# A change to a kernel

A Trainium2 kernel in Tile. Each change is traced through the code before it is run; then its result is given, and at the end why.

## The inputs

From the reference program:

~~~python
D_MODEL = 1024
BATCH = 1
SEQ = 512
DEPTH = 2
N_MIXERS = 4
RMS_EPS = 1e-6
LN_EPS = 1e-5
SSD_EXPAND = 2
SSD_D_INNER = SSD_EXPAND * D_MODEL
SSD_HEAD_DIM = 64
SSD_N_HEADS = SSD_D_INNER // SSD_HEAD_DIM
SSD_N_GROUPS = 8
SSD_HEADS_PER_GROUP = SSD_N_HEADS // SSD_N_GROUPS
SSD_D_STATE = 128
SSD_CONV = 4
SSD_CHUNK = 128
SSD_BC_DIM = SSD_N_GROUPS * SSD_D_STATE
SSD_CONV_DIM = SSD_D_INNER + 2 * SSD_BC_DIM
SSD_IN_DIM = SSD_D_INNER + SSD_CONV_DIM + SSD_N_HEADS
CONF_WIDTH = D_MODEL
CONF_KERNEL = 31
LRU_WIDTH = 1280
LRU_BLOCK = 256
LRU_N_BLOCKS = LRU_WIDTH // LRU_BLOCK
LRU_CONV = 4
LRU_C = 8.0
SGU_CHUNK = 128
SGU_FFN = 4 * D_MODEL
SGU_HALF = SGU_FFN // 2
SGU_GROUPS = 8
SGU_GROUP_DIM = SGU_HALF // SGU_GROUPS
FFN_HIDDEN = 2816
FFN_CONV = 3
kernel_name = 'hybrid_interleaved_ssd_conformer_rglru_gmlp'
_first_inputs = setup_inputs
_narrow_inputs = setup_inputs
~~~

The reference program's inputs, by name, type and shape:

~~~text
x: float32 [1, 512, 1024]
norm_mix: float32 [2, 1024]
norm_ffn: float32 [2, 1024]
norm_final: float32 [1024]
a_in_proj: float32 [1, 1024, 6176]
a_conv_w: float32 [1, 4, 4096]
a_conv_b: float32 [1, 4096]
a_dt_bias: float32 [1, 32]
a_log: float32 [1, 32]
a_d_skip: float32 [1, 32]
a_norm: float32 [1, 2048]
a_out_proj: float32 [1, 2048, 1024]
b_pw1_w: float32 [1, 1024, 2048]
b_pw1_b: float32 [1, 2048]
b_dw_w: float32 [1, 31, 1024]
b_dw_b: float32 [1, 1024]
b_ln_g: float32 [1, 1024]
b_ln_b: float32 [1, 1024]
b_pw2_w: float32 [1, 1024, 1024]
b_pw2_b: float32 [1, 1024]
c_in_w: float32 [0, 1024, 2560]
c_in_b: float32 [0, 2560]
c_conv_w: float32 [0, 4, 1280]
c_conv_b: float32 [0, 1280]
c_ga_w: float32 [0, 5, 256, 256]
c_ga_b: float32 [0, 5, 256]
c_gx_w: float32 [0, 5, 256, 256]
c_gx_b: float32 [0, 5, 256]
c_lambda: float32 [0, 1280]
c_out_w: float32 [0, 1280, 1024]
c_out_b: float32 [0, 1024]
d_in_w: float32 [0, 1024, 4096]
d_in_b: float32 [0, 4096]
d_ln_g: float32 [0, 2048]
d_ln_b: float32 [0, 2048]
d_sp_w: float32 [0, 8, 128, 128]
d_sp_b: float32 [0, 8, 128]
d_out_w: float32 [0, 2048, 1024]
d_out_b: float32 [0, 1024]
f_up_w: float32 [2, 1024, 5632]
f_conv_w: float32 [2, 3, 5632]
f_conv_b: float32 [2, 5632]
f_down_w: float32 [2, 2816, 1024]
~~~

## The kernel

This version passes the check below.

~~~python
from collections import deque
from contextlib import ExitStack, nullcontext
import numpy as np
import concourse.bass as bass
import concourse.tile as tile
from concourse import mybir
from concourse._compat import with_exitstack
F32 = mybir.dt.float32
F32R = mybir.dt.float32r
AF = mybir.ActivationFunctionType
ALU = mybir.AluOpType
PSUM = bass.MemoryType.PSUM
DRAM = bass.MemoryType.DRAM
P = 128
T = 512
D = 1024
KD = D // P
NG = 8
NH = 32
DI = 2048
FH = 2816
NF = FH // P
CK = 31
NCH = 4
RMS_EPS = 1e-6
LN_EPS = 1e-5
PE_J = (4, 4, 4, 4, 4, 4, 4, 5)
FPARTS = ((0, 8), (8, 16), (16, 22))
_COLS = {}
_n = 0
for _name, _w in (
    ("nm0", 8), ("nm1", 8), ("nf0", 8), ("nf1", 8), ("nfin", 8), ("an", 16),
    ("cw", 128), ("cb", 32), ("dsk", 16), ("p1b", 16), ("dw", 248), ("dwb", 8),
    ("lng", 8), ("lnb", 8), ("p2b", 8), ("fw0", 132), ("fb0", 44), ("fw1", 132),
    ("fb1", 44),
):
    _COLS[_name] = _n
    _n += _w
NCOL = _n
KINDS = {"in": KD, "out": DI // P, "up0": KD, "dn0": NF, "pw1": KD, "pw2": KD, "up1": KD, "dn1": NF}
def weight_units():
    seq = []
    def pair(kind, p, k0=0, k1=None):
        k1 = KINDS[kind] if k1 is None else k1
        seq.extend((kind, p, k) for k in range(k0, k1, 2))
    def two(kind, p, k0, k1):
        for k in range(k0, k1, 4):
            for q in (p, p + 1):
                seq.extend((kind, q, kk) for kk in range(k, min(k + 4, k1), 2))
    for g in range(NG):
        pair("in", 3 * g)
        if g == 5:
            for p in range(4):
                pair("out", p, 0, 8)
        pair("in", 3 * g + 1)
        if g != 1:
            pair("in", 3 * max(g - 1, 0) + 2)
    pair("in", 3 * 7 + 2)
    two("out", 0, 8, 16)
    pair("out", 2, 8, 16)
    pair("out", 3, 8, 16)
    def ffn(i):
        for a, b in FPARTS:
            for p in range(a, b):
                pair(f"up{i}", p)
            for p in range(4):
                pair(f"dn{i}", p, a, b)
    ffn(0)
    for p in range(8):
        pair("pw1", p)
    two("pw2", 0, 0, 8)
    pair("pw2", 2)
    pair("pw2", 3)
    ffn(1)
    return seq
class Weights:
    def __init__(self, tc, nc, src, raw, split, look):
        self.tc, self.after = tc, None
        self.nc, self.src, self.raw, self.split, self.look = nc, src, raw, split, look
        self.seq = weight_units()
        self.made = 0
        self.used = 0
        self.ready = deque()
        self.cur = None
        self.split_src = {}
    def _make(self):
        nc = self.nc
        kind, p, k = self.seq[self.made]
        if (kind, p) in self.split_src and k < self.split_src[kind, p][1]:
            pair = []
            for q, name in enumerate(("whi", "wlo")):
                t = self.split.tile([P, 2, 256], F32R, name=name, tag=name)
                nc.sync.dma_start(t.rearrange("p k c -> p (k c)").bitcast(F32), self.split_src[kind, p][0][:, k // 2, q, :])
                pair.append(t)
            self.ready.append(tuple(pair))
            self.made += 1
            return
        if self.cur is None or self.cur[0] != (kind, p) or not self.cur[1] <= k < self.cur[2]:
            n = 1
            while n < (2 if self.made > 1 else 1) and self.made + n < len(self.seq) and self.seq[self.made + n] == (kind, p, k + 2 * n):
                n += 1
            t = self.raw.tile([P, 4, 256], F32, name="wraw", tag="wraw")
            s = self.src[kind][p]
            self.load = nc.sync.dma_start(t[:, 0 : 2 * n, :], s[:, k : k + 2 * n, :])
            self.cur = ((kind, p), k, k + 2 * n, t)
        t = self.cur[3][:, k - self.cur[1] : k - self.cur[1] + 2, :]
        hi = self.split.tile([P, 2, 256], F32R, name="whi", tag="whi")
        lo = self.split.tile([P, 2, 256], F32R, name="wlo", tag="wlo")
        nc.gpsimd.tensor_scalar(hi, t, 1.0, 1.0, op0=ALU.mult, op1=ALU.mult)
        with self.tc.issue_after(self.after) if self.after else nullcontext():
            nc.vector.tensor_tensor(lo, t, hi, op=ALU.subtract)
        self.ready.append((hi, lo))
        self.made += 1
    def fill(self, n):
        while self.made < min(self.used + n, len(self.seq)):
            self._make()
    def get(self, key):
        self.fill(self.look)
        assert self.seq[self.used] == key, (self.seq[self.used], key)
        self.used += 1
        return self.ready.popleft()
@with_exitstack
def trunk(ctx, tc, a, out):
    nc = tc.nc
    pe, act, dve, pool = nc.tensor, nc.scalar, nc.vector, nc.gpsimd
    cst = ctx.enter_context(tc.tile_pool(name="cst", bufs=1))
    wr = ctx.enter_context(tc.tile_pool(name="wr", bufs=3))
    ws = ctx.enter_context(tc.tile_pool(name="ws", bufs=5))
    xp = ctx.enter_context(tc.tile_pool(name="xp", bufs=16))
    ap_ = ctx.enter_context(tc.tile_pool(name="ap", bufs=5))
    hp = ctx.enter_context(tc.tile_pool(name="hp", bufs=1))
    wk = ctx.enter_context(tc.tile_pool(name="wk", bufs=2))
    dr = ctx.enter_context(tc.tile_pool(name="dr", bufs=1, space=DRAM))
    pm = ctx.enter_context(tc.tile_pool(name="pm", bufs=4, space=PSUM))
    pc = ctx.enter_context(tc.tile_pool(name="pc", bufs=4, space=PSUM))
    W = Weights(tc, nc, a, wr, ws, 4)
    def wt(tag, shape=(P, T), bufs=None, dtype=F32):
        return wk.tile(list(shape), dtype, name=tag, tag=tag, **({} if bufs is None else {"bufs": bufs}))
    def u_tile():
        return wt("u", bufs=6)
    def cv_tile():
        return wt("cv", bufs=8)
    def mm_tile():
        return pm.tile([P, T], F32, name="mm", tag="mm")
    def c_tile():
        return pc.tile([P, T], F32, name="pc", tag="pc")
    tiny = cst.tile([P, 1], F32, name="tiny")
    dve.memset(tiny, 1.0)
    act.activation(tiny, tiny, AF.Copy)
    ones = cst.tile([P, P], F32, name="ones")
    dve.memset(ones, 1.0)
    ones_r = cst.tile([P, P], F32R, name="ones_r")
    dve.tensor_copy(ones_r, ones)
    warm = wt("sq", bufs=2)
    dve.memset(warm, 0.0)
    def idle(n, src=None):
        t = mm_tile()
        if src is not None:
            t = t[:, 0 : src.shape[1]]
        for _ in range(n):
            pe.matmul(t, lhsT=ones, rhs=con[:, 0:P].unsqueeze(1).broadcast_to([P, 4, P]) if src is None else src,
                      start=True, stop=True)
    idle(2, warm)
    gains0 = cst.tile([P, KD], F32, name="gains0")
    nc.scalar.dma_start(gains0, a["g0"])
    xin = [cv_tile() for _ in range(KD)]
    nc.sync.dma_start(xin[0], a["x"][0])
    W.fill(1)
    nc.sync.dma_start(xin[1], a["x"][1])
    W.fill(2)
    nc.sync.dma_start(xin[2], a["x"][2])
    nc.sync.dma_start(xin[3], a["x"][3])
    W.fill(3)
    for k in range(4, KD):
        nc.sync.dma_start(xin[k], a["x"][k])
    W.fill(5)
    dtw = cst.tile([P, KD, NH], F32, name="dtw")
    nc.sync.dma_start(dtw, a["dtw"])
    lo_c, hi_c = _COLS["cw"], _COLS["dsk"]
    parc = cst.tile([P, hi_c - lo_c], F32, name="parc")
    nc.sync.dma_start(parc, a["par"][:, lo_c:hi_c])
    con = cst.tile([P, 2 * P + 32], F32, name="con")
    nc.sync.dma_start(con, a["con"])
    dtp = cst.tile([NH, 2], F32, name="dtp")
    nc.sync.dma_start(dtp, a["dtp"])
    par = cst.tile([P, NCOL], F32, name="par")
    nc.sync.dma_start(par, a["par"])
    ident = con[:, 0:P]
    mask = con[:, P : 2 * P]
    mask32 = con[:, 2 * P : 2 * P + 32]
    def col(name, i, n=1):
        c = _COLS[name] + i
        if lo_c <= c < hi_c:
            return parc[:, c - lo_c : c - lo_c + n]
        return par[:, c : c + n]
    zeros = cst.tile([P, 4], F32, name="zeros")
    dve.memset(zeros, 0.0)
    eps_r = cst.tile([P, 1], F32, name="eps_r")
    dve.memset(eps_r, RMS_EPS)
    eps_l = cst.tile([P, 1], F32, name="eps_l")
    dve.memset(eps_l, LN_EPS)
    h = [hp.tile([P, T], F32, name=f"h{i}", tag=f"h{i}") for i in range(KD)]
    def split(hi, lo, src, gain=None):
        if gain is None:
            act.activation(hi, src, AF.Copy)
            dve.tensor_tensor(lo, src, hi, op=ALU.subtract)
        else:
            act.activation(hi, src, AF.Copy, scale=gain)
            dve.scalar_tensor_tensor(lo, in0=src, scalar=gain, in1=hi, op0=ALU.mult, op1=ALU.subtract)
        return hi, lo
    def split_x(src, gain):
        hi = xp.tile([P, T], F32R, name="xs", tag="xs")
        lo = xp.tile([P, T], F32R, name="xs", tag="xs")
        return split(hi, lo, src, gain)
    class Acts(list):
        def add(self, src, gain=None):
            q = len(self) % 2
            if q == 0:
                self.t = ap_.tile([P, 4, T], F32R, name="as", tag="as")
            self.append(split(self.t[:, 2 * q, :], self.t[:, 2 * q + 1, :], src, gain))
        def add_silu(self, src, scale, bias, after=None):
            q = len(self) % 2
            if q == 0:
                self.t = ap_.tile([P, 4, T], F32R, name="as", tag="as")
            hi, lo = self.t[:, 2 * q, :], self.t[:, 2 * q + 1, :]
            rounded = act.activation(hi, src, AF.Silu, scale=scale, bias=bias)
            self.append((hi, lo))
            def rest():
                act.activation(src, src, AF.Silu, scale=scale, bias=bias)
                dve.tensor_tensor(lo, src, hi, op=ALU.subtract)
            if after is None:
                rest()
            return rounded, rest
    class SqSum:
        def __init__(self):
            self.t = None
        def add(self, src):
            if self.t is None:
                self.t = wt("sqs", bufs=1)
                act.activation(self.t, src, AF.Square)
            else:
                s = wt("sq", bufs=2)
                act.activation(s, src, AF.Square)
                self.last = dve.tensor_tensor(self.t, self.t, s, op=ALU.add)
        def rstd(self, n, quick=False):
            ps = c_tile()
            if quick:
                pe.matmul(ps, lhsT=ones, rhs=self.t, start=True, stop=True)
            else:
                hi, lo = wt("sq", bufs=2, dtype=F32R), wt("sq", bufs=2, dtype=F32R)
                split(hi, lo, self.t)
                pe.matmul(ps, lhsT=ones_r, rhs=hi, start=True, stop=False)
                pe.matmul(ps, lhsT=ones_r, rhs=lo, start=False, stop=True)
            r = wt("rstd", bufs=2)
            act.activation(r, ps, AF.Sqrt, bias=eps_r, scale=1.0 / n)
            dve.reciprocal(r, r)
            return r
    def mm_unit(ps, key, xs, k0, k1):
        kind, p, k = key
        whi, wlo = W.get(key)
        for kk in range(2):
            xhi, xlo = xs[k + kk - k0]
            for m in range(2):
                c = slice(m * P, (m + 1) * P)
                pe.matmul(ps[m], lhsT=whi[:, kk, c], rhs=xhi, start=(k + kk == k0), stop=False)
                pe.matmul(ps[m], lhsT=wlo[:, kk, c], rhs=xhi, start=False, stop=False)
                pe.matmul(ps[m], lhsT=whi[:, kk, c], rhs=xlo, start=False, stop=(k + kk == k1 - 1))
    def mm_pair(kind, p, xs, k0=0, k1=None, hooks=None):
        k1 = KINDS[kind] if k1 is None else k1
        ps = [mm_tile(), mm_tile()]
        for i, k in enumerate(range(k0, k1, 2)):
            mm_unit(ps, (kind, p, k), xs, k0, k1)
            if hooks and i in hooks:
                hooks[i]()
        return ps
    def mm_two(kind, p, xs, k0, k1, hooks=None):
        ps = [[mm_tile(), mm_tile()], [mm_tile(), mm_tile()]]
        i = 0
        for k in range(k0, k1, 4):
            for q in range(2):
                for kk in range(k, min(k + 4, k1), 2):
                    mm_unit(ps[q], (kind, p + q, kk), xs, k0, k1)
                    if hooks and i in hooks:
                        hooks[i]()
                    i += 1
        return ps
    def scaled(ps, r):
        us = []
        for q in ps:
            u = u_tile()
            dve.tensor_tensor(u, q, r, op=ALU.mult)
            us.append(u)
        return us
    sq = SqSum()
    xs = []
    dps = c_tile()
    dtg = cst.tile([P, KD, NH], F32, name="dtg")
    dve.tensor_tensor(dtg, dtw, gains0.unsqueeze(2).broadcast_to([P, KD, NH]), op=ALU.mult)
    for k in range(KD):
        xs.append(split_x(xin[k], gains0[:, k : k + 1]))
    for k in range(KD):
        sq.add(xin[k])
    state = {}
    def start_rstd():
        for k in range(KD):
            j = k % 4
            pe.matmul(dps[NH * j : NH * (j + 1), :], lhsT=dtg[:, k, :], rhs=xin[k], start=(k < 4), stop=(k >= 4))
        state["r"] = sq.rstd(D)
    acs_d = dr.tile([NH, T], F32, name="acs_d")
    nac_d = dr.tile([NH, T], F32, name="nac_d")
    dec_d = dr.tile([NH, NCH], F32, name="dec_d")
    dtT = cst.tile([P, NCH, NH], F32, name="dtT")
    acT = cst.tile([P, NCH, NH], F32, name="acT")
    wendT = cst.tile([P, NCH, NH], F32, name="wendT")
    decb = cst.tile([P, NH, NCH], F32, name="decb")
    def dt_chain():
        r = state["r"]
        dv = u_tile()
        dve.tensor_tensor(dv, dps, r, op=ALU.mult)
        vps = c_tile()
        pe.matmul(vps[0:NH, :], lhsT=mask32, rhs=dv, start=True, stop=True)
        v = u_tile()[0:NH, :]
        na = cst.tile([NH, 1], F32, name="na")
        act.activation(na, dtp[:, 1:2], AF.Exp)
        dve.tensor_scalar(na, na, -1.0, None, op0=ALU.mult)
        dve.tensor_scalar(v, vps[0:NH, :], dtp[:, 0:1], None, op0=ALU.add)
        e = u_tile()[0:NH, :]
        act.activation(e, v, AF.Abs)
        act.activation(e, e, AF.Exp, scale=-1.0)
        o = u_tile()[0:NH, :]
        dve.tensor_scalar(o, e, 1.0, None, op0=ALU.add)
        l = cv_tile()[0:NH, :]
        act.activation(l, o, AF.Ln)
        dve.scalar_tensor_tensor(o, in0=o, scalar=1.0, in1=e, op0=ALU.subtract, op1=ALU.subtract)
        dve.tensor_tensor(l, l, o, op=ALU.subtract)
        dt = u_tile()[0:NH, :]
        dve.scalar_tensor_tensor(dt, in0=v, scalar=0.0, in1=l, op0=ALU.max, op1=ALU.add)
        da = cv_tile()[0:NH, :]
        dve.tensor_scalar(da, dt, na, None, op0=ALU.mult)
        acs = cv_tile()[0:NH, :]
        for c in range(NCH):
            b = slice(c * P, (c + 1) * P)
            dve.tensor_tensor_scan(
                acs[:, b], ones[0:NH, :], da[:, b], 0.0, op0=ALU.mult, op1=ALU.add
            )
        nc.sync.dma_start(acs_d, acs)
        nac = u_tile()[0:NH, :]
        dve.tensor_scalar(nac, acs, -1.0, None, op0=ALU.mult)
        nc.sync.dma_start(nac_d, nac)
        wend = cv_tile()[0:NH, :]
        dec = cst.tile([NH, NCH], F32, name="dec")
        for c in range(NCH):
            b = slice(c * P, (c + 1) * P)
            last = acs[:, (c + 1) * P - 1 : (c + 1) * P]
            act.activation(wend[:, b], nac[:, b], AF.Exp, bias=last)
            act.activation(dec[:, c : c + 1], last, AF.Exp)
        dve.tensor_tensor(wend, wend, dt, op=ALU.mult)
        nc.sync.dma_start(dec_d, dec)
        nc.sync.dma_start(
            decb.rearrange("p h c -> p (h c)"),
            dec_d.rearrange("h c -> (h c)").partition_broadcast(P),
        )
        state["dt"] = (dt, acs, wend)
    def dt_transposes():
        tp = c_tile().rearrange("p (s c h) -> p s c h", s=4, c=NCH)
        for i, src in enumerate(state["dt"]):
            for c in range(NCH):
                pe.transpose(tp[:, i, c, :], src[:, c * P : (c + 1) * P], ident[0:NH, 0:NH])
        for i, dst in enumerate((dtT, acT, wendT)):
            act.activation(dst, tp[:, i], AF.Copy)
    def conv4(us, tiles, after=None):
        outs = []
        for u, i in zip(us, tiles):
            o = cv_tile()
            act.activation(o, u, AF.Identity, scale=col("cw", 4 * i + 3))
            outs.append(o)
        for d in range(1, 4):
            for u, o, i in zip(us, outs, tiles):
                dve.scalar_tensor_tensor(
                    o[:, d:], in0=u[:, : T - d], scalar=col("cw", 4 * i + 3 - d), in1=o[:, d:],
                    op0=ALU.mult, op1=ALU.add,
                )
        for o, i in zip(outs, tiles):
            with tc.issue_after(after) if after else nullcontext():
                act.activation(o, o, AF.Silu, bias=col("cb", i))
        return outs
    def ab_tile():
        return wt("ab", (P, 6, T), bufs=2)
    def load_acs(g):
        ab = ab_tile()
        nc.sync.dma_start(
            ab[:, 0:4, :].rearrange("p h t -> p (h t)"),
            acs_d[4 * g : 4 * g + 4, :].rearrange("h t -> (h t)").partition_broadcast(P),
        )
        nac = nac_d[4 * g : 4 * g + 4, :].rearrange("(j q) t -> q j t", q=2)
        for q in range(2):
            nc.sync.dma_start(ab[64 * q : 64 * q + 64, 4:6, :], nac[q].partition_broadcast(64))
        return ab
    def core(g, bm, cm, x0, x1):
        st = {}
        def stage_a():
            ab = st["acs"]
            cbp, xq0, xq1, btp = c_tile(), c_tile(), c_tile(), c_tile()
            for c in range(NCH):
                b = slice(c * P, (c + 1) * P)
                pe.matmul(cbp[:, b], lhsT=bm[:, b], rhs=cm[:, b], start=True, stop=True)
            for x, q in ((x0, xq0), (x1, xq1)):
                for c in range(NCH):
                    b = slice(c * P, (c + 1) * P)
                    pe.transpose(q[:, b], x[:, b], ident)
            for c in range(NCH - 1):
                b = slice(c * P, (c + 1) * P)
                pe.transpose(btp[:, b], bm[:, b], ident)
            for c in range(NCH):
                for j in range(4):
                    e = ab[:, j, c * P : (c + 1) * P]
                    with tc.issue_after(state["copy"]) if g == 1 else nullcontext():
                        act.activation(e, e, AF.Relu, bias=acT[:, c, 4 * g + j : 4 * g + j + 1], scale=-1.0)
            state["exp"] = act.activation(ab, ab, AF.Exp, scale=-1.0).ins
            btok = wt("btok", (P, 3, P), bufs=1)
            act.activation(btok.rearrange("p c n -> p (c n)"), btp[:, 0 : 3 * P], AF.Copy)
            cbm = wt("cbm", bufs=1).rearrange("p (c t) -> p c t", c=NCH)
            dve.tensor_tensor(
                cbm, cbp.rearrange("p (c t) -> p c t", c=NCH),
                mask.unsqueeze(1).broadcast_to([P, NCH, P]), op=ALU.mult,
            )
            xdt = wt("xdt", (P, NCH, 256), bufs=1)
            xst = wt("xst", (P, NCH - 1, 256), bufs=1)
            for dst, srcT, n in ((xdt, dtT, NCH), (xst, wendT, NCH - 1)):
                for j, q in ((0, xq0), (1, xq1)):
                    dve.tensor_tensor(
                        dst[:, :, j * P : (j + 1) * P].rearrange("p c (h e) -> p c h e", h=2),
                        q[:, 0 : n * P].rearrange("p (c h e) -> p c h e", c=n, h=2),
                        srcT[:, 0:n, 4 * g + 2 * j : 4 * g + 2 * j + 2].unsqueeze(3).broadcast_to([P, n, 2, 64]),
                        op=ALU.mult,
                    )
            for c in range(NCH):
                e = ab[:, 0:4, c * P : (c + 1) * P]
                dve.tensor_tensor(e, e, cbm[:, c, :].unsqueeze(1).broadcast_to([P, 4, P]), op=ALU.mult)
            st.update(btok=btok, xdt=xdt, xst=xst)
        def stage_b():
            ab = st["acs"]
            u01, u2 = c_tile(), c_tile()
            for c in range(NCH - 1):
                q = u01[:, c * 256 : (c + 1) * 256] if c < 2 else u2[:, 0:256]
                pe.matmul(q, lhsT=st["btok"][:, c, :], rhs=st["xst"][:, c, :], start=True, stop=True)
            yd = [c_tile(), c_tile()]
            for c in range(NCH):
                for j in range(4):
                    pe.matmul(
                        yd[j // 2][64 * (j % 2) : 64 * (j % 2) + 64, c * P : (c + 1) * P],
                        lhsT=st["xdt"][:, c, 64 * j : 64 * j + 64],
                        rhs=ab[:, j, c * P : (c + 1) * P],
                        start=True, stop=True,
                    )
            s = wt("state", (P, 3, 256), bufs=1)
            state["copy"] = act.activation(s[:, 0, :], u01[:, 0:256], AF.Copy).ins
            for c in (1, 2):
                dve.tensor_tensor(
                    s[:, c, :].rearrange("p (h e) -> p h e", h=4),
                    s[:, c - 1, :].rearrange("p (h e) -> p h e", h=4),
                    decb[:, 4 * g : 4 * g + 4, c].unsqueeze(2).broadcast_to([P, 4, 64]), op=ALU.mult,
                )
                q = u01[:, 256:512] if c == 1 else u2[:, 0:256]
                dve.tensor_tensor(s[:, c, :], s[:, c, :], q, op=ALU.add)
            st.update(s=s, yd=yd)
        def stage_c():
            yo = [c_tile(), c_tile()]
            for c in range(1, NCH):
                b = slice(c * P, (c + 1) * P)
                for j in range(2):
                    pe.matmul(
                        yo[j][:, b], lhsT=st["s"][:, c - 1, j * P : (j + 1) * P], rhs=cm[:, b],
                        start=True, stop=True,
                    )
            st["yo"] = yo
            ab = st["acs"]
            ys = []
            for j, x in ((0, x0), (1, x1)):
                dve.scalar_tensor_tensor(
                    x, in0=x, scalar=col("dsk", 2 * g + j), in1=st["yd"][j], op0=ALU.mult, op1=ALU.add
                )
            for j in range(2):
                dve.tensor_tensor(ab[:, 4 + j, P:], ab[:, 4 + j, P:], yo[j][:, P:], op=ALU.mult)
            for j, x in ((0, x0), (1, x1)):
                dve.tensor_tensor(x[:, P:], x[:, P:], ab[:, 4 + j, P:], op=ALU.add)
        def stage_d(zs):
            for x, z in zip((x0, x1), zs):
                dve.tensor_tensor(x, x, z, op=ALU.mult)
            for j, x in ((0, x0), (1, x1)):
                state["ysq"].add(x)
                ysplit.add(x, col("an", 2 * g + j))
        return st, stage_a, stage_b, stage_c, stage_d
    def z_evac(ps):
        zs = scaled(ps, state["r"])
        for z in zs:
            act.activation(z, z, AF.Silu)
        return zs
    state["ysq"] = SqSum()
    ysplit = Acts()
    prev = None
    def nop():
        pass
    for g in range(NG):
        if prev:
            st, sa, sb, sc, sd = prev
        hk = {}
        if g == 0:
            hk = {3: start_rstd}
        elif g == 1:
            def first():
                dt_transposes()
                prev[0]["acs"] = load_acs(0)
            hk = {0: first, 1: sa}
        else:
            hk = {0: sa}
        ps = mm_pair("in", 3 * g, xs, hooks=hk)
        bm, cm = conv4(scaled(ps, state["r"]), (16 + g, 24 + g), state["exp"] if g == 1 else None)
        if g == 5:
            for p in range(4):
                ps = mm_pair("out", p, ysplit, 0, 8)
                for m in range(2):
                    act.activation(h[2 * p + m], ps[m], AF.Copy)
            del ysplit[:8]
        ps = mm_pair("in", 3 * g + 1, xs, hooks={0: sb, 3: sc} if prev else None)
        x0, x1 = conv4(scaled(ps, state["r"]), (2 * g, 2 * g + 1))
        if g == 0:
            dt_chain()
        else:
            acs = load_acs(g)
        if prev:
            if g > 1:
                zs = z_evac(mm_pair("in", 3 * (g - 1) + 2, xs))
            sd(zs)
        else:
            zs = z_evac(mm_pair("in", 2, xs))
        prev = core(g, bm, cm, x0, x1)
        if g:
            prev[0]["acs"] = acs
    st, sa, sb, sc, sd = prev
    xre = []
    ps = mm_pair("in", 23, xs, hooks={0: sa, 3: sb})
    zs = z_evac(ps)
    def tail():
        sc()
        sd(zs)
    def yrstd():
        state["yr"] = state["ysq"].rstd(DI)
    class Lazy:
        def __getitem__(self, i):
            return ysplit[i]
    hs = {}
    def h_done(m, gains):
        hs["sq"].add(h[m])
        hs["xs"].append(split_x(h[m], gains(m)))
    def out_evac(p, ps):
        xr = []
        for m in range(2):
            t = u_tile()
            nc.sync.dma_start(t, a["x"][2 * p + m])
            xr.append(t)
        for m in range(2):
            dve.tensor_tensor(h[2 * p + m], h[2 * p + m], ps[m], op=ALU.add)
        for m in range(2):
            dve.tensor_tensor(h[2 * p + m], h[2 * p + m], state["yr"], op=ALU.mult)
        for m in range(2):
            dve.tensor_tensor(h[2 * p + m], h[2 * p + m], xr[m], op=ALU.add)
        for m in range(2):
            h_done(2 * p + m, lambda i: col("nf0", i))
    hs["sq"], hs["xs"] = SqSum(), []
    ps = mm_two("out", 0, Lazy(), 8, 16, hooks={0: tail, 5: yrstd})
    out_evac(0, ps[0])
    out_evac(1, ps[1])
    for p in (2, 3):
        ps = mm_pair("out", p, ysplit, 8, 16)
        out_evac(p, ps)
    AHEAD = [("pw1", p, k) for p in range(1, 8) for k in (0, 4)] + [("pw2", 0, 0), ("pw2", 1, 0)]
    for kind, p, k in AHEAD:
        if (kind, p) not in W.split_src:
            n = 4 if kind == "pw1" else 2
            W.split_src[kind, p] = (dr.tile([P, n, 2, T], F32, name=f"{kind}s{p}", tag=f"{kind}s{p}"), 2 * n)
    def presplit():
        b = None
        for i in range(len(AHEAD) + 1):
            after = yield
            prev = b
            if i < len(AHEAD):
                kind, p, k = AHEAD[i]
                b = ab_tile()
                with tc.issue_after(W.load.ins):
                    nc.sync.dma_start(
                        b[:, 0:2, :].rearrange("p u (k c) -> p (u k) c", k=2), a[kind][p][:, k : k + 4, :]
                    )
            if prev is not None:
                kind, p, k = AHEAD[i - 1]
                o = prev[:, 2:6, :].rearrange("p (u q) t -> p u q t", q=2)
                r = o.bitcast(F32R)
                with tc.issue_after(after[0].ins), tc.issue_after(after[1].ins):
                    for u in range(2):
                        act.activation(r[:, u, 0, :], prev[:, u, :], AF.Copy)
                        dve.tensor_tensor(r[:, u, 1, :], prev[:, u, :], r[:, u, 0, :], op=ALU.subtract)
                nc.gpsimd.dma_start(W.split_src[kind, p][0][:, k // 2 : k // 2 + 2], o)
        yield
    def ffn(i, finish, last=None):
        fx, fsq = hs["xs"], hs["sq"]
        box = {}
        ahead = presplit() if i == 0 else None
        if ahead:
            next(ahead)
        def get_r():
            box["r"] = fsq.rstd(D)
        for pi, (pa, pb) in enumerate(FPARTS):
            acts = Acts()
            for p in range(pa, pb):
                ps = mm_pair(f"up{i}", p, fx, hooks={3: get_r} if p == 0 else None)
                us = scaled(ps, box["r"])
                os_ = []
                for u, j in zip(us, (p, NF + p)):
                    o = cv_tile()
                    act.activation(o, u, AF.Identity, scale=col(f"fw{i}", 3 * j + 2), bias=col(f"fb{i}", j))
                    os_.append(o)
                for d in (1, 2):
                    for u, o, j in zip(us, os_, (p, NF + p)):
                        dve.scalar_tensor_tensor(
                            o[:, d:], in0=u[:, : T - d], scalar=col(f"fw{i}", 3 * j + 2 - d), in1=o[:, d:],
                            op0=ALU.mult, op1=ALU.add,
                        )
                silu = act.activation(os_[0], os_[0], AF.Silu)
                prod = dve.tensor_tensor(os_[0], os_[0], os_[1], op=ALU.mult)
                acts.add(os_[0])
                if ahead and p > 4:
                    ahead.send((silu, prod))
            for p in range(4):
                if last and pb == NF and p == 3:
                    last(acts, pa, pb)
                    break
                ps = mm_pair(f"dn{i}", p, acts, pa, pb)
                for m in range(2):
                    dve.tensor_tensor(h[2 * p + m], h[2 * p + m], ps[m], op=ALU.add)
                if pi == len(FPARTS) - 1:
                    if p == 0:
                        hs["sq"], hs["xs"] = SqSum(), []
                    for m in range(2):
                        finish(2 * p + m)
    ffn(0, lambda m: h_done(m, lambda i: col("nm1", i)))
    cx, csq = hs["xs"], hs["sq"]
    gd = [dr.tile([P, 4 + T], F32, name=f"gd{i}") for i in range(3)]
    for t in gd:
        nc.scalar.dma_start(t[:, 0:4], zeros)
    box = {}
    def get_r():
        box["r"] = csq.rstd(D, True)
    ys = []
    m0s1 = wt("xdt", (P, NCH, 256), bufs=1).rearrange("p c e -> p (c e)")
    def taps(p):
        n = 4 * PE_J[p]
        if p % 3 == 0:
            box["wd"] = ab_tile().rearrange("p h t -> p (h t)")
        c = (p % 3) * 2 * T
        wd = box["wd"][:, c : c + 32 * n]
        nc.gpsimd.dma_start(wd, a["wd"][:, 128 * sum(PE_J[:p]) : 128 * sum(PE_J[: p + 1])])
        return wd.rearrange("p (n e) -> p n e", e=32)
    def glu(p, ps, wd):
        ta, tb = scaled(ps, box["r"])
        act.activation(tb, tb, AF.Sigmoid, bias=col("p1b", 8 + p))
        dve.scalar_tensor_tensor(ta, in0=ta, scalar=col("p1b", p), in1=tb, op0=ALU.add, op1=ALU.mult)
        t = ap_.tile([P, 4, T], F32, name="as", tag="as")
        acc = [cv_tile(), u_tile()]
        dw = lambda d: col("dw", CK * p + CK - 1 - d)
        d2 = 4 * PE_J[p] + 1
        act.activation(acc[0], ta, AF.Identity, scale=dw(0), bias=col("dwb", p))
        act.activation(acc[1][:, d2:], ta[:, : T - d2], AF.Copy, scale=dw(d2))
        if p < 7:
            nc.gpsimd.dma_start(gd[p % 3][:, 4:], ta)
            for s in range(4):
                nc.gpsimd.dma_start(
                    t[32 * s : 32 * s + 32], gd[p % 3][:, s : s + T].rearrange("(b c) t -> c b t", b=4)
                )
        else:
            for s in range(4):
                pool.memset(t[32 * s : 32 * s + 32, :, 0 : 4 - s], 0.0)
            for b in range(4):
                for s in range(4):
                    o, i = t[32 * s : 32 * s + 32, b, 4 - s :], ta[32 * b : 32 * b + 32, : T - 4 + s]
                    if s % 2:
                        act.activation(o, i, AF.Copy)
                    else:
                        nc.sync.dma_start(o, i)
        for i, d in enumerate(range(d2 + 1, CK)):
            o = acc[i % 2]
            dve.scalar_tensor_tensor(
                o[:, d:], in0=ta[:, : T - d], scalar=dw(d), in1=o[:, d:], op0=ALU.mult, op1=ALU.add
            )
        if p < 7:
            merge(p, acc)
        return p, t, wd, acc
    def merge(p, acc):
        d2 = 4 * PE_J[p] + 1
        dve.tensor_tensor(acc[0][:, d2:], acc[0][:, d2:], acc[1][:, d2:], op=ALU.add)
        if p > 2:
            dve.tensor_tensor(acc[0], acc[0], box["m0"], op=ALU.subtract)
    def dwconv(p, t, wd, acc):
        ps = c_tile()
        for j in range(PE_J[p]):
            for b in range(4):
                box["pe"] = pe.matmul(
                    ps[32 * b : 32 * b + 32, 4 * j : T], lhsT=wd[:, j * 4 + b, :], rhs=t[:, b, 0 : T - 4 * j],
                    start=(j == 0), stop=(j == PE_J[p] - 1),
                )
        y = acc[0]
        if p == 7:
            with tc.issue_after(box["sq"].last.ins):
                merge(p, acc)
        box["y"] = dve.tensor_tensor(y, y, ps, op=ALU.add)
        if p == 0:
            mp = c_tile()
            pe.matmul(mp, lhsT=ones, rhs=y, start=True, stop=True)
            m0 = m0s1[:, 0:T]
            act.activation(m0, mp, AF.Copy, scale=1.0 / P)
            box["m0"] = m0
        if p < 3:
            dve.tensor_tensor(y, y, box["m0"], op=ALU.subtract)
        ys.append(y)
        if p == 0:
            box["s1"] = m0s1[:, T : 2 * T]
            act.activation(box["s1"], y, AF.Copy)
            box["sq"] = SqSum()
        elif p < 7:
            dve.tensor_tensor(box["s1"], box["s1"], y, op=ALU.add)
        if p < 7:
            box["sq"].add(y)
    pend = deque()
    for p in range(8):
        hk = {}
        if p == 0:
            hk = {1: get_r}
        elif p > 2:
            hk = {3: lambda: dwconv(*pend.popleft())}
        wd = taps(p)
        ps = mm_pair("pw1", p, cx, hooks=hk)
        pend.append(glu(p, ps, wd))
    for q in pend:
        dwconv(*q)
    W.after = box["y"].ins
    stp = [c_tile(), c_tile()]
    sq7 = wt("sq", bufs=2)
    act.activation(sq7, ys[7], AF.Square)
    with tc.issue_after(box["pe"].ins):
        for j, t in enumerate((box["s1"], box["sq"].t, ys[7], sq7)):
            for c in range(NCH):
                b = slice(c * P, (c + 1) * P)
                pe.matmul(
                    stp[j % 2][:, b], lhsT=t[:, b], rhs=ones,
                    start=(j < 2 and c == 0), stop=(j > 1 and c == NCH - 1), skip_group_check=True,
                )
    s1c, sqc = (t.rearrange("p (c n) -> p c n", c=NCH)[:, :, 0] for t in stp)
    def across(v):
        ps = c_tile()
        for c in range(NCH):
            pe.matmul(
                ps[:, c * P : (c + 1) * P], lhsT=v[:, c : c + 1].broadcast_to([P, P]), rhs=ident,
                start=True, stop=True,
            )
        return ps
    muc = cst.tile([P, NCH], F32, name="muc")
    var = cst.tile([P, NCH], F32, name="var")
    dve.tensor_scalar(muc, s1c, 1.0 / D, None, op0=ALU.mult)
    mu = across(muc)
    dve.tensor_tensor(var, muc, muc, op=ALU.mult)
    dve.scalar_tensor_tensor(var, in0=sqc, scalar=1.0 / D, in1=var, op0=ALU.mult, op1=ALU.subtract)
    act.activation(var, var, AF.Sqrt, bias=eps_l)
    act.activation(tiny, var[:, 0:1], AF.Silu)
    rsc = cst.tile([P, NCH], F32, name="rsc")
    dve.reciprocal(rsc, var)
    rs = across(rsc)
    px = Acts()
    ts = []
    def center(p):
        t = wt("sq" if p % 2 else "rstd", bufs=2)
        with tc.issue_after(box["n"]) if p > 1 else nullcontext():
            dve.tensor_tensor(t, ys[p], mu, op=ALU.subtract)
        ts.append(t)
    def norm(p):
        box["n"] = dve.tensor_tensor(ts[p], ts[p], rs, op=ALU.mult).ins
        return px.add_silu(ts[p], col("lng", p), col("lnb", p), p < 2 or None)
    center(0)
    center(1)
    rests = [norm(p) for p in range(2)]
    for _, rest in rests:
        with tc.issue_after(rests[1][0].ins):
            rest()
    for p in range(2, 8):
        center(p)
        norm(p)
    hs["sq"], hs["xs"] = SqSum(), []
    def pw2_evac(p, ps):
        for m in range(2):
            i = 2 * p + m
            dve.scalar_tensor_tensor(h[i], in0=ps[m], scalar=col("p2b", i), in1=h[i], op0=ALU.add, op1=ALU.add)
        for m in range(2):
            h_done(2 * p + m, lambda i: col("nf1", i))
    ps = mm_two("pw2", 0, px, 0, 8)
    pw2_evac(0, ps[0])
    pw2_evac(1, ps[1])
    W.after = None
    for p in (2, 3):
        pw2_evac(p, mm_pair("pw2", p, px))
    hg = []
    fin = SqSum()
    def done(m):
        fin.add(h[m])
        o = cv_tile()
        act.activation(o, h[m], AF.Copy, scale=col("nfin", m))
        hg.append(o)
    def turned(ps, half, c):
        for q in range(4):
            pe.transpose(ps[:, q * P : (q + 1) * P], hg[4 * half + q][:, c * P : (c + 1) * P], ident)
        return ps
    def last(acts, pa, pb):
        units = [W.get(("dn1", 3, k)) for k in range(pa, pb, 2)]
        ms = (KD - 2, KD - 1)
        hg.extend(cv_tile() for _ in ms)
        r = cst.tile([P, NCH], F32, name="rfin")
        act.activation(tiny, fin.t[:, 0:1], AF.Sqrt)
        def product(b, mid=None, at=1):
            ps = [mm_tile(), mm_tile()]
            gate = None
            for i, (whi, wlo) in enumerate(units):
                if mid and i == at:
                    gate = mid()
                for kk in range(2):
                    k = 2 * i + kk
                    xhi, xlo = acts[k]
                    for m in range(2):
                        c = slice(m * P, (m + 1) * P)
                        for j, (w, x) in enumerate(((whi, xhi), (wlo, xhi), (whi, xlo))):
                            with tc.issue_after(gate) if gate else nullcontext():
                                pe.matmul(
                                    ps[m][:, b], lhsT=w[:, kk, c], rhs=x[:, b],
                                    start=(k == 0 and j == 0), stop=(k == pb - pa - 1 and j == 2),
                                )
            return ps
        def summed(b, ps):
            for i, m in enumerate(ms):
                dve.tensor_tensor(h[m][:, b], h[m][:, b], ps[i][:, b], op=ALU.add)
            for m in ms:
                q = wt("sq", bufs=2)[:, b]
                sqr = act.activation(q, h[m][:, b], AF.Square)
                add = dve.tensor_tensor(fin.t[:, b], fin.t[:, b], q, op=ALU.add)
            with tc.issue_after(sqr.ins):
                for m in ms:
                    hgi = act.activation(hg[m][:, b], h[m][:, b], AF.Copy, scale=col("nfin", m))
            return hgi.ins, add.ins
        def scales(cs):
            stp = mm_tile()
            for c in cs:
                last_sum = pe.matmul(
                    stp[:, c : c + 1], lhsT=fin.t[:, c * P : (c + 1) * P], rhs=ones[:, 0:1], start=True, stop=True
                ).ins
            rc = r[:, cs[0] : cs[-1] + 1]
            act.activation(rc, stp[:, cs[0] : cs[-1] + 1], AF.Sqrt, bias=eps_r, scale=1.0 / D)
            dve.reciprocal(rc, rc)
            return last_sum
        def emit(i, half, c, ps, after=None):
            o = u_tile()
            if i % 2:
                with tc.issue_after(after[0]) if after else nullcontext():
                    act.activation(o, ps, AF.Copy, scale=r[:, c : c + 1])
            else:
                with tc.issue_after(after[1]) if after else nullcontext():
                    dve.tensor_scalar(o, ps, r[:, c : c + 1], None, op0=ALU.mult)
            queue = nc.scalar if i > 5 and i % 2 else nc.sync
            queue.dma_start(out[c * P : (c + 1) * P, half * T : (half + 1) * T], o)
        parts = (slice(0, T // 2), slice(T // 2, 3 * P), slice(3 * P, T))
        ps = product(parts[0])
        summed(parts[0], ps)
        tok = {(0, c): turned(c_tile(), 0, c) for c in (0, 1)}
        def first():
            gate = scales((0, 1))
            for c in (0, 1):
                emit(c, 0, c, tok[0, c])
            return gate
        ps = product(parts[1], first)
        for c in (0, 1):
            tok[1, c] = turned(c_tile(), 1, c)
        after = summed(parts[1], ps)
        emit(2, 1, 0, tok[1, 0], after)
        emit(3, 1, 1, tok[1, 1], after)
        def second():
            return scales((2,))
        ps = product(parts[2], second, 2)
        tok[0, 2] = turned(c_tile(), 0, 2)
        tok[1, 2] = turned(c_tile(), 1, 2)
        tok[0, 3] = turned(mm_tile(), 0, 3)
        after = summed(parts[2], ps)
        emit(4, 0, 2, tok[0, 2], after)
        emit(5, 1, 2, tok[1, 2], after)
        scales((3,))
        tok[1, 3] = turned(c_tile(), 1, 3)
        emit(6, 0, 3, tok[0, 3])
        emit(7, 1, 3, tok[1, 3])
    ffn(1, done, last)
def _pairs(w, cols):
    k = w.shape[0] // P
    v = np.concatenate([w[:, None, c : c + P] for pr in cols for c in pr], axis=1)
    v = v.reshape(k, P, len(cols), 2 * P)
    return np.ascontiguousarray(v.transpose(2, 1, 0, 3))
def _chan(v):
    v = np.asarray(v)
    return v.reshape(-1, P).T
def _taps(w):
    k, c = w.shape
    return w.reshape(k, c // P, P).transpose(2, 1, 0).reshape(P, -1)
def _layout(i):
    f = {k: np.asarray(v) for k, v in i.items()}
    o = {}
    o["x"] = np.ascontiguousarray(f["x"][0].T.reshape(KD, P, T))
    w = f["a_in_proj"][0]
    cols = []
    for g in range(NG):
        cols += [
            (4096 + P * g, 5120 + P * g),
            (2048 + 256 * g, 2048 + 256 * g + P),
            (256 * g, 256 * g + P),
        ]
    o["in"] = _pairs(w, cols)
    o["dtw"] = np.ascontiguousarray(w[:, 6144:6176].reshape(KD, P, NH).transpose(1, 0, 2))
    seq4 = [(256 * p, 256 * p + P) for p in range(4)]
    o["out"] = _pairs(f["a_out_proj"][0], seq4)
    for l in range(2):
        o[f"up{l}"] = _pairs(f["f_up_w"][l], [(P * p, FH + P * p) for p in range(NF)])
        o[f"dn{l}"] = _pairs(f["f_down_w"][l], seq4)
    o["pw1"] = _pairs(f["b_pw1_w"][0], [(P * p, D + P * p) for p in range(8)])
    o["pw2"] = _pairs(f["b_pw2_w"][0], seq4)
    dww = f["b_dw_w"][0]
    wd = []
    for p, nj in enumerate(PE_J):
        w4 = dww[CK - 1 - np.arange(1, 4 * nj + 1), P * p : P * (p + 1)].reshape(nj, 4, 4, 32)[:, ::-1]
        d = np.zeros((4, 32, nj, 4, 32), np.float32)
        for c in range(32):
            d[:, c, :, :, c] = w4[:, :, :, c].transpose(1, 0, 2)
        wd.append(d.reshape(P, -1))
    o["wd"] = np.ascontiguousarray(np.concatenate(wd, axis=1))
    parts = {
        "nm0": _chan(f["norm_mix"][0]), "nm1": _chan(f["norm_mix"][1]),
        "nf0": _chan(f["norm_ffn"][0]), "nf1": _chan(f["norm_ffn"][1]),
        "nfin": _chan(f["norm_final"]), "an": _chan(f["a_norm"][0]),
        "cw": _taps(f["a_conv_w"][0]), "cb": _chan(f["a_conv_b"][0]),
        "dsk": _chan(np.repeat(f["a_d_skip"][0], 64)),
        "p1b": _chan(f["b_pw1_b"][0]), "dw": _taps(dww), "dwb": _chan(f["b_dw_b"][0]),
        "lng": _chan(f["b_ln_g"][0]), "lnb": _chan(f["b_ln_b"][0]), "p2b": _chan(f["b_pw2_b"][0]),
        "fw0": _taps(f["f_conv_w"][0]), "fb0": _chan(f["f_conv_b"][0]),
        "fw1": _taps(f["f_conv_w"][1]), "fb1": _chan(f["f_conv_b"][1]),
    }
    o["par"] = np.ascontiguousarray(np.concatenate([parts[k] for k in _COLS], axis=1))
    o["g0"] = np.ascontiguousarray(parts["nm0"])
    o["dtp"] = np.ascontiguousarray(np.stack([f["a_dt_bias"][0], f["a_log"][0]], axis=1))
    s = np.arange(P)
    o["con"] = np.concatenate(
        [np.eye(P), s[None, :] >= s[:, None], (s[:, None] % 32) == np.arange(32)[None, :]], axis=1
    ).astype(np.float32)
    return o
def kernel(**inputs):
    import concourse.bacc as bacc
    from concourse.bass_utils import run_bass_kernel_spmd
    nc = bacc.Bacc("TRN2", target_bir_lowering=False, num_devices=1)
    arrays, aps = {}, {}
    for name, v in _layout(inputs).items():
        arrays[f"{name}_dram"] = v
        aps[name] = nc.dram_tensor(f"{name}_dram", v.shape, mybir.dt.from_np(v.dtype), kind="ExternalInput").ap()
    out = nc.dram_tensor("y_dram", (T, D), F32, kind="ExternalOutput").ap()
    with tile.TileContext(nc, schedule_with_timeline_sim=True) as tc:
        trunk(tc, aps, out)
    r = run_bass_kernel_spmd(nc, [arrays], core_ids=[0])
    return r.results[0]["y_dram"].reshape(1, T, D)
~~~

## The check

Each version is built for the chip and then run in the instruction-level simulator with its race detector on. The run must end, and the outputs must be finite and agree with the reference within bounds. A version can fail by a data race, a semaphore race, a deadlock, NaN or inf, wrong values, a read of memory that it has not written, or a refusal by the build. The simulator fills memory that was never written with NaN and refuses most reads of bytes that still belong to an earlier tile. Tile gives a tile its slot at its first write; tiles of one tag take their slots in the order in which the code first writes them, while other ready work may be reordered; a deadlock over slots is found when the kernel is built.

## Change 1, to the kernel above

~~~diff
--- before.py
+++ after.py
@@ -307,10 +307,9 @@
             pe.matmul(dps[NH * j : NH * (j + 1), :], lhsT=dtg[:, k, :], rhs=xin[k], start=(k < 4), stop=(k >= 4))
         state["r"] = sq.rstd(D)
     acs_d = dr.tile([NH, T], F32, name="acs_d")
-    nac_d = dr.tile([NH, T], F32, name="nac_d")
     dec_d = dr.tile([NH, NCH], F32, name="dec_d")
     dtT = cst.tile([P, NCH, NH], F32, name="dtT")
-    acT = cst.tile([P, NCH, NH], F32, name="acT")
+    nacT = cst.tile([P, NCH, NH], F32, name="nacT")
     wendT = cst.tile([P, NCH, NH], F32, name="wendT")
     decb = cst.tile([P, NH, NCH], F32, name="decb")
     def dt_chain():
@@ -346,7 +345,6 @@
         nc.sync.dma_start(acs_d, acs)
         nac = u_tile()[0:NH, :]
         dve.tensor_scalar(nac, acs, -1.0, None, op0=ALU.mult)
-        nc.sync.dma_start(nac_d, nac)
         wend = cv_tile()[0:NH, :]
         dec = cst.tile([NH, NCH], F32, name="dec")
         for c in range(NCH):
@@ -366,8 +364,8 @@
         for i, src in enumerate(state["dt"]):
             for c in range(NCH):
                 pe.transpose(tp[:, i, c, :], src[:, c * P : (c + 1) * P], ident[0:NH, 0:NH])
-        for i, dst in enumerate((dtT, acT, wendT)):
-            act.activation(dst, tp[:, i], AF.Copy)
+        for i, (dst, sign) in enumerate(((dtT, 1.0), (nacT, -1.0), (wendT, 1.0))):
+            act.activation(dst, tp[:, i], AF.Copy, scale=sign)
     def conv4(us, tiles, after=None):
         outs = []
         for u, i in zip(us, tiles):
@@ -392,9 +390,9 @@
             ab[:, 0:4, :].rearrange("p h t -> p (h t)"),
             acs_d[4 * g : 4 * g + 4, :].rearrange("h t -> (h t)").partition_broadcast(P),
         )
-        nac = nac_d[4 * g : 4 * g + 4, :].rearrange("(j q) t -> q j t", q=2)
+        acs = acs_d[4 * g : 4 * g + 4, :].rearrange("(j q) t -> q j t", q=2)
         for q in range(2):
-            nc.sync.dma_start(ab[64 * q : 64 * q + 64, 4:6, :], nac[q].partition_broadcast(64))
+            nc.sync.dma_start(ab[64 * q : 64 * q + 64, 4:6, :], acs[q].partition_broadcast(64))
         return ab
     def core(g, bm, cm, x0, x1):
         st = {}
@@ -415,8 +413,8 @@
                 for j in range(4):
                     e = ab[:, j, c * P : (c + 1) * P]
                     with tc.issue_after(state["copy"]) if g == 1 else nullcontext():
-                        act.activation(e, e, AF.Relu, bias=acT[:, c, 4 * g + j : 4 * g + j + 1], scale=-1.0)
-            state["exp"] = act.activation(ab, ab, AF.Exp, scale=-1.0).ins
+                        act.activation(e, e, AF.Exp, bias=nacT[:, c, 4 * g + j : 4 * g + j + 1])
+            state["exp"] = act.activation(ab[:, 4:6, :], ab[:, 4:6, :], AF.Exp).ins
             btok = wt("btok", (P, 3, P), bufs=1)
             act.activation(btok.rearrange("p c n -> p (c n)"), btp[:, 0 : 3 * P], AF.Copy)
             cbm = wt("cbm", bufs=1).rearrange("p (c t) -> p c t", c=NCH)
@@ -436,7 +434,10 @@
                     )
             for c in range(NCH):
                 e = ab[:, 0:4, c * P : (c + 1) * P]
-                dve.tensor_tensor(e, e, cbm[:, c, :].unsqueeze(1).broadcast_to([P, 4, P]), op=ALU.mult)
+                dve.scalar_tensor_tensor(
+                    e, in0=e, scalar=1.0, in1=cbm[:, c, :].unsqueeze(1).broadcast_to([P, 4, P]),
+                    op0=ALU.min, op1=ALU.mult,
+                )
             st.update(btok=btok, xdt=xdt, xst=xst)
         def stage_b():
             ab = st["acs"]
~~~

### Trace

1. The hunks, in order.
- Hunk 1: the DRAM tile `nac_d` goes; the `cst` tile `acT` becomes `nacT`, same shape [128, 4, 32].
- Hunk 2: the store `dma_start(nac_d, nac)` goes; `nac` (tag `u`) stays.
- Hunk 3: the three evacuations of PSUM tile `tp` gain `scale=sign`, with -1.0 for `nacT`.
- Hunk 4: rows 4:6 of `ab` (tag `ab`, 2 slots) load from `acs_d` instead of `nac_d`.
- Hunk 5: the 16 ScalarE activations on `ab[:, j, chunk]` go from Relu to Exp with bias `nacT`; the wide Exp shrinks from all six rows to rows 4:6 and loses `scale=-1.0`.
- Hunk 6: the mask product on VectorE becomes `scalar_tensor_tensor` with `min 1.0`, then `mult` by `cbm`.

2. Removed names. Is `nac_d` or `acT` still referenced? `nac_d` stood in its declaration, the store and `load_acs`; all three are changed. `acT` stood in its declaration, `dt_transposes` and the Relu bias; all three are changed. `nac` keeps a reader, `act.activation(wend[:, b], nac[:, b], AF.Exp, bias=last)`, so its `u` slot is released after those four activations. The removed store took with it one wait on VectorE's write of `nac` and the wait of the two row 4:6 loads on that store. Those loads now read `acs_d` and depend on `nc.sync.dma_start(acs_d, acs)`, as the row 0:4 load does through the same tile.

3. Who writes `nacT`? `dt_transposes` transposes `state["dt"] = (dt, acs, wend)`, so `tp[:, 1, c, :]` holds acs with time on partitions: [128, 32] for c = 0..3. The copy with `sign` -1.0 gives nacT[s, c, h] = -acs[h, 128c + s]. It is traced in hook 0 of the g = 1 `mm_pair` (`first`), and the first reader is `sa` in hook 1. Copy with an immediate scale out of PSUM on ScalarE fits `out = func(scale * in + bias)`. `tp[:, 3]` is never written and never read, since i runs 0..2.

4. Rows 4:6. `acs_d[4g:4g+4]` as "(j q) t -> q j t": `acs[q]` is [2, 512], heads 4g+q and 4g+2+q, broadcast to partitions 64q..64q+63. For g = 0: q = 0 takes heads 0, 2 and q = 1 takes heads 1, 3. For g = 7: heads 28..31, inside 32 rows. Old value: exp(-1 · nac) = exp(acs). New value: exp(acs) directly. da = dt · na with na = -exp(a_log) < 0 and dt ≥ 0, so acs ≤ 0 and this result lies in [0, 1]. Identical values reach `stage_c`.

5. Rows 0:4, the exponent. `ab[p, j, t]` = acs[4g+j, t] on every partition p = s. Within chunk c:
- Old: Relu(-acs_t + acs_s), then Exp with scale -1, giving exp(-max(0, acs_s - acs_t)), always in [0, 1].
- New: exp(acs_t - acs_s), then min with 1.0.
acs falls along each chunk, because the scan restarts at 0.0 per chunk and adds da ≤ 0. For t ≥ s the exponent is ≤ 0 and both forms give exp(acs_t - acs_s); at t = s it is 0 and the result 1. For t < s the exponent is positive, and the new Exp yields more than 1 where the old chain yielded exactly 1.

6. Can the positive side overflow? The largest exponent is at t = 0, s = 127: the sum of 127 values dt · exp(a_log). fp32 exp overflows above about 88.7, so a mean dt · |A| above 88.7 / 127 ≈ 0.70 suffices. With |A| = 16 that needs dt ≈ 0.044; with |A| = 1 it needs dt ≈ 0.70, which is softplus(0) = 0.693 almost exactly. `setup_inputs` is not printed, so the ranges of `a_log` and `a_dt_bias` are not known. dt is softplus of a projection of a normalised input plus a bias, over 32 heads and 4 chunks, and one head in one chunk is enough. Under customary SSD parameters the threshold is crossed easily. An inf in `ab[:, j, chunk]`, written by the new Exp, is therefore likely.

7. Where does that inf go? The only reader of rows 0:4 before the matmuls is hunk 6: `(e min 1.0) mult cbm`. min(+inf, 1.0) = 1.0. `cbm` = `cbp` · `mask` with mask[s, t] = (t ≥ s), so `cbm` is 0 at t < s and the product is 1 · 0 = 0, not inf · 0. The loop c = 0..3 covers `ab[:, 0:4, 0:512]`, every element the 16 Exps wrote. `stage_b` then reads `rhs=ab[:, j, chunk]`, finite throughout. On plain arithmetic the inf is absorbed one instruction later and the outputs match the old ones.

8. Does the absorption close the matter? The inf is still the stored output of a ScalarE instruction and the tensor input `in0` of a VectorE instruction. The check lists NaN or inf as a failure, and that class covers a value on the way as well as in an output. The old chain never held a non-finite value: the Relu bounded the Exp argument at ≤ 0. The Trainium skill, "ScalarE: Activation LUTs", gives exp(+Inf) = +Inf and a clamp of out-of-range inputs; whether a finite argument of several hundred yields +inf or the largest float in the simulator, the Trainium skill does not say. A float32 exp gives +inf. The suspicion stays open.

9. Legality of hunk 6. `e` is [128, 4, 128] in SBUF; `in1` is `cbm[:, c, :]` broadcast to the same shape, also SBUF, both from partition 0, so the same-start-partition rule of "VectorE: DVE Perf Modes" is met. The scalar is an immediate. Both operands have two free dims. That page's companion notes one layout of three 3-D patterns that carries no immediate; which layout this instruction takes is not stated, which leaves a small chance of refusal at build. Output equals `in0` exactly, with no partial overlap.

10. Ordering and neighbours. On ScalarE in `stage_a`, per group: 16 Exps, one Exp on rows 4:6, the `btok` copy; the count is unchanged at 18. VectorE's hunk 6 now depends on the 16 Exps instead of the wide one; Tile tracks both through tile `ab`. `state["exp"]` is still set in `stage_a` of group 0 before `conv4(..., state["exp"])` at g = 1. `tc.issue_after(state["copy"])` for core 1 points at `stage_b` of core 0, traced earlier, so no cycle arises. No tag gains a tile and SBUF use is unchanged; `ab` slots rotate as before.

11. Weighing. No race, deadlock or unwritten read was found, and the final values equal the old ones provided min absorbs the overflow. A build refusal of hunk 6 would come first but is improbable. The fault met first in the run is the unclamped Exp on the t < s half, in `stage_a` of the first group with a head whose chunk decay passes 88.7; it holds on every schedule once the inputs reach that size. A pass needs either small decays or an intermediate inf that goes unreported, with `op0=ALU.min` as the closing line. The forecast is an inf on the way, with a pass the next most likely.

Verdict before the run: it produces NaN or inf (chance of passing: 40 in 100).

### Result

The version produced NaN or inf.

~~~text
NonfiniteError: dt.float32@ab_3173_set+1536:[[3072, 128], [1, 128]]_acted has 2679 nonfinite elements, 16.351318359375%
~~~

## Trying a fix

Steps 6 and 11 found it: 2679 of the 128 × 128 outputs of the new Exp at `ab` offset 1536, likely j = 3, chunk 0, are nonfinite (16.351318359375%). The exponent must be bounded at 0 before Exp; a VectorE `min` keeps the single ScalarE pass and drops no transfer saving.

~~~diff
--- before.py
+++ after.py
@@ -413,7 +413,9 @@
                 for j in range(4):
                     e = ab[:, j, c * P : (c + 1) * P]
-                    with tc.issue_after(state["copy"]) if g == 1 else nullcontext():
-                        act.activation(e, e, AF.Exp, bias=nacT[:, c, 4 * g + j : 4 * g + j + 1])
-            state["exp"] = act.activation(ab[:, 4:6, :], ab[:, 4:6, :], AF.Exp).ins
+                    dve.tensor_scalar(
+                        e, e, nacT[:, c, 4 * g + j : 4 * g + j + 1], 0.0, op0=ALU.add, op1=ALU.min
+                    )
+            with tc.issue_after(state["copy"]) if g == 1 else nullcontext():
+                state["exp"] = act.activation(ab, ab, AF.Exp).ins
             btok = wt("btok", (P, 3, P), bufs=1)
             act.activation(btok.rearrange("p c n -> p (c n)"), btp[:, 0 : 3 * P], AF.Copy)
~~~

Rows 0:4 now hold min(acs_t - acs_s, 0) and rows 4:6 hold acs ≤ 0, so the wide Exp stays within [0, 1]; the later `min 1.0` is harmless. Sixteen VectorE operations per group replace sixteen ScalarE ones, with no new tile or slot. The remaining risks are a refusal of the mixed pointer and immediate scalars, the immediate in `scalar_tensor_tensor`, or a changed schedule; all look small, so a pass is likely. Chance of passing: 90 in 100.

The patched version passed the check.

The run confirms that bounding the exponent at 0 before Exp cures the fault: no inf is formed. `nac_d` stays out and rows 0:4 keep one ScalarE pass. Given up are the change's clamp fused into the mask product, whose `min` is now idle, and the start of Exp on single slices. The wide Exp waits for all six rows. No run tested the moved `issue_after` alone, and the patched version was not run on a chip.

## Why change 1 failed

The deciding rule comes from the message: the simulator rejects a non-finite activation result at once, so `op0=ALU.min` comes too late. Before the change, Relu bounded the argument over the masked half as well. Likely only the checker objects: by the code, min(+inf, 1.0) = 1.0 times the zero of `cbm` gives 0 before any matmul reads `ab` (not run).

The trace in hindsight. Steps 5, 6 and 8 decided it, and they hold. Step 6 rested on the unprinted `setup_inputs` and on a guess from customary SSD parameters; the failing run bears out its forecast. The result settles step 8: the simulator's Exp gives a non-finite value, and it is reported at that instruction. It settles the doubt of step 9 too: the build accepted the new `scalar_tensor_tensor`, which the patched version keeps and passes with. Step 7's absorption of an inf by the min was not run, since the patched version forms no inf. No second fault showed.

To carry over. When a change moves a clamp from before an Exp to after it, bound the Exp argument over every element the instruction covers, masked ones included. The simulator rejects a non-finite activation result even when the next instruction would remove it.
